# A change to a kernel

A Trainium2 kernel in raw Bass. Each change is traced through the code before it is run; then its result is given, and at the end why.

## The inputs

From the reference program:

~~~python
D_MODEL = 2048
BATCH = 1
SEQ = 512
DEPTH = 2
DEC_BATCH = 8
DEC_SEQ = 8
PAST_LEN = 2048
PAGE_SIZE = 128
D_A = D_MODEL // 2
HD_A = 64
N_Q_A = D_A // HD_A
N_KV_A = 4
GROUP_A = N_Q_A // N_KV_A
WINDOW = 128
D_B = D_MODEL // 2
DK_B = 128
DV_B = 128
H_B = D_B // DV_B
D_QKV_B = 2 * H_B * DK_B + H_B * DV_B
DN_CONV = 4
DN_CHUNK = 64
D_C = D_MODEL
CF_CONV = 31
N_EVEN = (DEPTH + 1) // 2
N_ODD = DEPTH // 2
D_IN_EVEN = N_Q_A * HD_A + 2 * N_KV_A * HD_A + D_A + D_QKV_B + 2 * H_B + D_B
D_IN_ODD = 3 * D_C
EPS = 1e-6
kernel_name = 'hybrid_swa_gdn_conformer_step'
_drawn_inputs = setup_inputs
def setup_inputs(seed: int = 0) -> dict:
    key = jax.random.key(seed)
    ks = jax.random.split(key, 24)
    f32 = jnp.float32
    def nrm(k, shape, scale):
        return jax.random.normal(k, shape, f32) * scale
    buf = min(WINDOW, PAST_LEN)
    dt = jnp.exp(jax.random.uniform(ks[12], (N_EVEN, H_B), f32, math.log(1e-3), math.log(1e-1)))
    return {
        'x_prompt': nrm(ks[0], (BATCH, SEQ, D_MODEL), 1.0),
        'x_sample': nrm(ks[1], (DEC_BATCH, DEC_SEQ, D_MODEL), 1.0),
        'cache_win_k': nrm(ks[2], (N_EVEN, DEC_BATCH, buf, N_KV_A, HD_A), 1.0),
        'cache_win_v': nrm(ks[3], (N_EVEN, DEC_BATCH, buf, N_KV_A, HD_A), 1.0),
        'state_dn': nrm(ks[4], (N_EVEN, DEC_BATCH, H_B, DK_B, DV_B), 0.1),
        'state_dn_conv': nrm(ks[5], (N_EVEN, DEC_BATCH, DN_CONV - 1, D_QKV_B), 1.0),
        'state_cf_conv': nrm(ks[6], (N_ODD, DEC_BATCH, CF_CONV - 1, D_C), 1.0),
        'norm_gain': 1.0 + nrm(ks[7], (DEPTH, D_MODEL), 0.02),
        'w_in_even': nrm(ks[8], (N_EVEN, D_MODEL, D_IN_EVEN), D_MODEL ** -0.5),
        'w_out_even': nrm(ks[9], (N_EVEN, D_A + D_B, D_MODEL), (D_A + D_B) ** -0.5),
        'attn_sinks': nrm(ks[10], (N_EVEN, N_Q_A), 0.5),
        'dn_conv_w': nrm(ks[11], (N_EVEN, DN_CONV, D_QKV_B), DN_CONV ** -0.5),
        'dn_a_log': jnp.log(jax.random.uniform(ks[13], (N_EVEN, H_B), f32, 1.0, 16.0)),
        'dn_dt_bias': dt + jnp.log(-jnp.expm1(-dt)),
        'dn_norm_gain': 1.0 + nrm(ks[14], (N_EVEN, DV_B), 0.02),
        'w_in_odd': nrm(ks[15], (N_ODD, D_MODEL, D_IN_ODD), D_MODEL ** -0.5),
        'w_out_odd': nrm(ks[16], (N_ODD, D_C, D_MODEL), D_C ** -0.5),
        'cf_conv_w': nrm(ks[17], (N_ODD, CF_CONV, D_C), CF_CONV ** -0.5),
        'cf_conv_b': nrm(ks[18], (N_ODD, D_C), 0.02),
        'cf_ln_gain': 1.0 + nrm(ks[19], (N_ODD, D_C), 0.02),
        'cf_ln_bias': nrm(ks[20], (N_ODD, D_C), 0.02),
        'final_norm_gain': 1.0 + nrm(ks[21], (D_MODEL,), 0.02),
    }
def setup_inputs(seed=0):
    import zlib
    import numpy as np
    out = dict(_drawn_inputs(seed))
    spreads = {}
    factors = {'attn_sinks': 32.622,
     'dn_norm_gain': 7.064,
     'cf_conv_b': 4.439,
     'cf_ln_gain': 31.198,
     'cf_ln_bias': 30.246,
     'final_norm_gain': 7.609}
    for name, (base, spread) in spreads.items():
        noise = np.random.default_rng([zlib.crc32(name.encode()), seed]).standard_normal(out[name].shape)
        drawn = base * np.exp(spread * noise) if base else spread * noise
        out[name] = jnp.asarray(drawn.astype(out[name].dtype))
    for name, factor in factors.items():
        out[name] = (out[name] * factor).astype(out[name].dtype)
    return out
~~~

## The kernel

This version passes the check below. Parts that the changes do not touch are left out, as marked.

~~~python
from contextlib import ExitStack
import numpy as np
import concourse.bass as bass
from concourse import mybir
F32 = mybir.dt.float32
F32R = mybir.dt.float32r
ALU = mybir.AluOpType
ACT = mybir.ActivationFunctionType
AX_X = mybir.AxisListType.X
P = 128
D = 2048
KT = D // P
NB, NT = 8, 8
SEQ = 512
NC = SEQ // P
NS = NB * NT
HP, HS = SEQ // 2, NS // 2
HALF = HP + HS
# ... lines 19 to 21 left out
EPS = 1e-6
CF = 31
CP = CF - 1
LEVELS, FIRST = 7, 3
# ... lines 26 to 34 left out
C_ID, C_TRI, C_ONE = 0, 128, 256
C_NEG = C_CAU = 384
C_LVL = C_CAU + 256
C_BLK = C_LVL + (LEVELS - FIRST) * 128
# ... lines 39 to 55 left out
class Steps:
    def __init__(self, sem, names):
        self.sem, self.names, self.index = sem, names, {n: i for i, n in enumerate(names)}
    def at(self, name, it=0):
        return it * len(self.names) + self.index[name] + 1
class Tally:
    def __init__(self, sem):
        self.sem, self.k = sem, 0
    def inc(self, ins):
        ins.then_inc(self.sem, 1)
        self.k += 1
# ... lines 67 to 85 stand in the diff
_groups = [["k_tok"], ["v_tok"], ["norm"], [], ["gram"], ["gcum"]] + [[]] * 7
SAMP_PLAN = [[(n, None) for n in g] for g in _groups] + [[] for _ in range(13, 48)]
for _g in range(H // 2):
    for _piece in range(4):
        SAMP_PLAN[10 + 8 * _g + _piece].append((ST_PIECES[_piece], _g))
    for _at, _n in ((2, ("tr", _g)), (3, ("u", _g)), (4, ("o", _g)), (5, ("ns", 2 * _g)),
                    (7, ("ns", 2 * _g + 1))):
        SAMP_PLAN[13 + 8 * _g + _at].append(_n)
SAMP_PLAN[46] = [("o_chan", None)]
ATT0 = 49
SATT0 = ATT0 + 3 * 16 - 1
SPE = counts([n if h is None else f"{n}{h}" for g in SAMP_PLAN for n, h in g])
SD = counts(["kg", "ssum", "vs", "dmask", "dmask2", "Mt", "Mtb", "attn", "mc", "solve", "Xt"]
            + [f"{s}{h}" for g in range(H // 2) for s, h in (("r", g), ("vp", g), ("o", g), ("S", 2 * g), ("S", 2 * g + 1))]
            + ["on"])
SA = counts(["sq", "decay"] + [f"{s}{g}" for g in range(H // 2) for s in ("ks", "q")] + ["osq"])
SP_ = counts(["gB", "nrm", "rn", "bn", "bp", "B"] + [f"vx{h}" for h in range(H)]
             + ["f1", "f2", "f3", "f4", "f5"])
SATT_PLAN = {1: "last_turn", 3: "last", 5: "scores", 11: "turn", 13: "turn_new", 16: "v_new0", 19: "weigh0", 22: "v_new1",
             25: "weigh1"}
# ... lines 106 to 114 stand in the diff
DVE_PLAN |= {30: ["on"]}
_at = {(n if h is None else f"{n}{h}"): i for i, g in enumerate(SAMP_PLAN) for n, h in g}
_at["low"] = _at["gcum"] + 3
_after = {"kg": "k_tok", "ssum": "norm", "vs": "v_tok", "dmask": "gcum", "dmask2": "gcum", "Mt": "gcum",
          "Mtb": "gcum", "attn": "gcum", "mc": "low", "solve": "low", "Xt": "low",
          "on": f"ns{H - 1}"}
_after |= {f"{s}{g}": f"{q}{g}" for g in range(H // 2) for s, q in (("r", "tr"), ("vp", "u"), ("o", "o"))}
_after |= {f"S{h}": f"ns{h}" for h in range(H)}
_aact = {"sq": "k_tok", "decay": "gcum", "osq": f"o{H // 2 - 1}"}
# ... lines 124 to 130 left out
SAMP_DVE, SAMP_ACT = by_slot(SD, _after), by_slot(SA, _aact)
LN_SQ = {3: range(0, 6), 4: range(6, 12), 5: range(12, 16)}
LN_Y = {7: (0, 1), 8: (2, 3), 9: (4, 5), 10: (6, 7), 11: (8, 9)} | {k + 2: (k,) for k in range(10, 13)}
LN_Y |= {15: (13, 14)}
SAD = counts(["bias0", "bias1", "bias2", "max", "max2", "neg", "sub", "den", "inv", "prob", "turned_new",
              "out0", "out1"])
# ... lines 137 to 143 stand in the diff
assert POOL_TAPS % 3 == 0
ZRING = 7
LOW_LAG = (2, 12, 2, 2)
HI_BASE = (0, 2 * KT, 3 * KT, 5 * KT)
LO_BASE = (0, KT, 3 * KT // 2, 5 * KT // 2)
SQ_BASE = {1: 2 * KT, 3: 3 * KT + 2}
SUM_BASE = {1: 0, 3: KT}
NORM_START, NORM_VG, NORM_LN, NORM_END = 0, 2, 4, 5
# ... lines 152 to 160 left out
def hybrid_step(nc, x, wt, w_ab, const, param, dn_prev, state_in, k_cache, v_cache, cf_prev,
# ... lines 162 to 164 left out
    with ExitStack() as ctx:
# ... lines 166 to 177 left out
        small = sb("small", [P, 464])
        arena = sb("arena", [P, 12076])
        acc = ctx.enter_context(nc.psum_tensor("acc", [P, 2, 2, 512], F32))
        gp = ctx.enter_context(nc.psum_tensor("gp", [P, 4, 512], F32))
        ident, tri, ones = cst[:, C_ID:C_ID + P], cst[:, C_TRI:C_TRI + P], cst[:, C_ONE:C_ONE + P]
# ... lines 183 to 189 left out
        def bank4(lo, n=1):
            return gp[:, lo:lo + n, :].rearrange("p b (c t) -> p (b c) t", t=P)
# ... lines 192 to 205 left out
        kqv = [kqv0, kqv1]
        kg = cut(SEQ).rearrange("p (c t) -> p c t", t=P)
        vs = cut(SEQ).rearrange("p (c t) -> p c t", t=P)
        attn = cut(SEQ).rearrange("p (c t) -> p c t", t=P)
# ... lines 210 to 218 left out
        fa = full[:, 0:8, :].rearrange("p k t -> p (k t)")
        dec = fa[:, 0:512].rearrange("p (c t) -> p c t", t=P)
        mt = fa[:, 512:1024].rearrange("p (c t) -> p c t", t=P)
        mtl = [fa[:, 1024 + 512 * i:1536 + 512 * i].rearrange("p (c t) -> p c t", t=P) for i in range(2)]
        g_row = fa[:, 2048:2560].rearrange("p (c t) -> p c t", t=P)
        g_turned = arena[0:H, 10364:10876]
        x_d, a1_d = (fa[:, 2560 + 256 * i:2816 + 256 * i].rearrange("p (c t) -> p c t", t=HP2) for i in range(2))
# ... lines 226 to 233 stand in the diff
        cw = [small[:, 40:52], small[:, 52:64]]
        ssum, nrm, rn = small[:, 64:72], small[:, 72:80], small[:, 80:88]
        bp, bn = small[:, 88:92], small[:, 92:96]
        osum, f_a, f_b = small[:, 96:100], small[:, 100:104], small[:, 104:108]
        mhalf = small[:, 108:124]
        dng = small[:, 124:125]
# ... lines 240 to 243 left out
        def tiny(n):
            nonlocal cb
            cb += n
            assert cb <= 296
            return sm4[:, cb - n:cb]
        nmax, esum, esink, dsink = ([tiny(4), tiny(4)] for _ in range(4))
        amax, nmax_s, esum_s, amax_s, dsink_s = tiny(4), tiny(8), tiny(8), tiny(8), tiny(8)
        sos, ssum_s, nrm_s, rn_s = tiny(8), tiny(16)[0:NS], tiny(16)[0:NS], tiny(16)[0:NS]
        bn_s, bp_s, fa_s, fb_s = (tiny(8)[0:NS] for _ in range(4))
# ... lines 253 to 259 stand in the diff
        wab_in, wab_scaled, ident_in = sem("wab_in"), sem("wab_scaled"), sem("ident_in")
        ab_copied, ab_out = sem("ab_copied"), sem("ab_out")
        sq_taken = sem("sq_taken")
        cst_in, par_in, prev_in = sem("cst_in"), sem("par_in"), sem("prev_in")
        raw_in = [sem("raw_in0"), sem("raw_in1")]
        whi_done, wlo_done = sem("whi_done"), sem("wlo_done")
# ... lines 266 to 275 left out
        pe_h, dve_h = Steps(sem("pe_head"), PE_HEAD), Steps(sem("dve_head"), DVE_HEAD)
        act_h, pool_h = Steps(sem("act_head"), ACT_HEAD), Steps(sem("pool_head"), POOL_HEAD)
        conv_tanh, conv_done = sem("conv_tanh"), sem("conv_done")
        conv_silu = sem("conv_silu")
# ... lines 280 to 313 left out
        v_tok = arena[:, 2304:3328].rearrange("p (c r d) -> p c r d", c=NC, r=2)
# ... lines 315 to 325 left out
        s0 = [a.rearrange("p (b d) -> p b d", b=NB) for a in
              (fa[:, 2304:3328], arena[:, 7424:8448], arena[:, 2304:3328], arena[:, 3328:4352])]
# ... lines 328 to 369 left out
        NORM_CHUNKS = [a * HALF + o_ for a in range(2) for o_ in (0, P, HALF - P)]
# ... lines 371 to 384 left out
        def _(sp):
# ... lines 386 to 391 left out
            for a in range(2):
# ... lines 393 to 398 left out
                if a == 0:
                    sp.dma_start(ident, const[:, C_ID:C_ID + P]).then_inc(ident_in, 16)
# ... lines 401 to 405 left out
            def sampled_state(h):
                if h == 0:
                    sp.wait_ge(dve_h.sem, dve_h.at("y", H - 1))
                    sp.wait_ge(state_out, 16 * H)
                    sp.wait_ge(dnc_stored, 16)
                if h == 2:
                    sp.wait_ge(samp_dve, SD["Xt"])
# ... lines 413 to 462 left out
        def _(pe):
# ... lines 464 to 507 left out
            def channel_sums(source, start, stop, chunks=range(6), sums=gp[:, 3, :]):
                for c in chunks:
                    lo = NORM_CHUNKS[c]
# ... lines 511 to 513 left out
            def spread_roots(norm, chunks=range(6)):
                pe.wait_ge(root_wide, norm + 1)
                for c in chunks:
                    lo = NORM_CHUNKS[c]
# ... lines 518 to 597 left out
            def gates_by_token():
                pe.wait_ge(ab_out, 1)
                pe.wait_ge(cst_in, 16)
                for c in range(NC):
                    pe.matmul(gp[:, 0, 16 * c:16 * c + 16], ab_t[:, c * P:(c + 1) * P], ab_sel, start=True, stop=True)
                pe.matmul(gp[0:NS, 0, 64:80], ab_t[:, SEQ:SEQ + NS], ab_sel, start=True, stop=True).then_inc(prep_pe, 1)
            def gate_sums():
# ... lines 605 to 607 left out
                pe.matmul(gp[:, 1, 80:144], ones[0:NS, :], gmask.rearrange("p h b -> p (h b)"), start=True, stop=True)
                for c in range(NC):
                    pe.matmul(gp[0:H, 2, c * P:(c + 1) * P], gates[:, :, KG, c], tri, start=True, stop=True)
                pe.matmul(gp[:, 1, 0:32], tri, gk, start=True, stop=True)
                pe.matmul(gp[:, 1, 32:64], ones, gk, start=True, stop=True)
# ... lines 613 to 615 left out
            def head_step(it, kb, name):
                kt, qt, vt = kqv[kb][:, 0, :], kqv[kb][:, 1, :], kqv[kb][:, 2, :]
                ck = lambda c: slice(c * P, (c + 1) * P)
                cd = lambda c: slice(c * HP2, (c + 1) * HP2)
                if name == "kv_tok":
                    pe.wait_ge(conv_silu, 3 * it + 3)
                    if not (isinstance(it, int) and it == 0):
                        pe.wait_ge(dve_h.sem, dve_h.at("y", it - 1))
                    else:
                        pe.wait_ge(prep, 4)
# ... lines 626 to 638 stand in the diff
                elif name[0] == "a":
                    l = int(name[1])
                    pe.wait_ge(pool_h.sem, pool_h.at(f"L{l}", it))
                    pe.wait_ge(dve_h.sem, dve_h.at("X" if l == FIRST else f"X{l - 1}", it))
                    for c in range(NC):
                        for h_ in diagonal if l < LEVELS - 1 else (upper,):
                            ins = pe.matmul(gp[h_, 1, cd(c)], mtl[l % 2][:, c, h_], x_d[:, c, :], start=True, stop=True)
                elif name[0] == "x":
                    l = int(name[1])
                    pe.wait_ge(act_h.sem, act_h.at(f"A{l}", it))
                    if l > FIRST:
                        pe.wait_ge(dve_h.sem, dve_h.at(f"T{l - 1}" if l - 1 in IN_BLOCKS else f"X{l - 1}", it))
                    if l < LEVELS - 1:
                        for c in range(NC):
# ... lines 653 to 656 left out
                        if l not in IN_BLOCKS:
                            for c in range(NC):
# ... lines 659 to 661 left out
                    else:
                        for c in range(NC):
                            ins = pe.matmul(gp[lower, 3, cd(c)], a1_d[:, c, :], xt[:, c, upper], start=True, stop=True)
                elif name == "o_chan":
                    pe.wait_ge(dve_h.sem, dve_h.at("on", it))
                    for c in range(NC):
                        ins = pe.transpose(gp[:, 0, ck(c)], on[:, c, :], ident)
                elif name[0:2] == "so":
                    c = int(name[2])
                    pe.wait_ge(dve_h.sem, dve_h.at(f"vp{c}", it))
                    pe.matmul(gp[:, 3, 0:P], kg[:, c, :], vp, start=True, stop=True)
                    ins = pe.matmul(gp[:, 0, 0:P], attn[:, c, :], vp, start=True, stop=True)
                elif name[0] == "s":
                    c = int(name[1])
                    pe.wait_ge(dve_h.sem, dve_h.at(f"o{c - 1}", it))
                    if c > 1:
                        pe.wait_ge(act_h.sem, act_h.at(f"q{c - 1}", it))
                    pe.matmul(gp[:, 0, 0:P], kt[:, ck(c)], st, start=True, stop=True)
                    ins = pe.matmul(gp[:, 1, 0:P], qt[:, ck(c)], st, start=True, stop=True)
                elif name[0] == "u":
                    c = int(name[1])
                    pe.wait_ge(dve_h.sem, dve_h.at(f"X{LEVELS - 1}" if c == 0 else f"r{c}", it))
                    ins = pe.matmul(gp[:, 2, 0:P], xt[:, c, :], vs[:, 0, :] if c == 0 else rr,
                                    start=True, stop=True)
                ins.then_inc(pe_h.sem, 1)
            def head_unit(hp, it=None, kb=0):
                for ti in range(4):
                    for e in range(8):
                        proj(2 * hp + (1 + ti) // 2, (1 + ti) % 2, e)
                        if 8 * ti + e == 0 and not (isinstance(it, int) and it == 0):
                            head_step(it - 1, 1 - kb, "o_chan")
                        if 8 * ti + e in PE_PLAN:
                            head_step(it, kb, PE_PLAN[8 * ti + e])
# ... lines 695 to 706 left out
            def samp_step(name, h=None):
                col = lambda h: slice((h % 4) * P, (h % 4 + 1) * P)
                sc = lambda h: slice(h * NS, (h + 1) * NS)
                if name == "k_tok":
                    pe.wait_ge(dve_h.sem, dve_h.at("y", H - 1))
                    pe.wait_ge(conv_silu, 3 * H)
                    for h in range(H):
                        ins = pe.transpose(gp[0:NS, h // 4, col(h)], samp[:, h, 0, :], ident)
                elif name == "v_tok":
                    pe.wait_ge(samp_dve, SD["kg"])
                    for h in range(H):
                        ins = pe.transpose(gp[0:NS, 2 + h // 4, col(h)], samp[:, h, 2, :], ident)
                elif name == "norm":
                    pe.wait_ge(samp_act, SA["sq"])
# ... lines 721 to 724 left out
                elif name == "gram":
                    pe.wait_ge(samp_dve, SD["ssum"])
# ... lines 727 to 729 left out
                elif name == "gcum":
                    pe.wait_ge(samp_dve, SD["vs"])
# ... lines 732 to 735 left out
                elif name in ST_PIECES:
# ... lines 737 to 739 left out
                    if piece == 0:
                        pe.wait_ge(samp_dve, SD["dmask"] if g == 0 else SD[f"vp{g - 1}"])
# ... lines 742 to 747 left out
                elif name == "tr":
                    pe.wait_ge(samp_act, SA[f"ks{h}"])
                    pe.wait_ge(samp_dve, SD[f"S{2 * h - 1}"] if h else SD["attn"])
# ... lines 751 to 893 left out
            def out_section(n0, turn):
# ... lines 895 to 898 left out
                norm = NORM_VG if turn == 1 else NORM_END
                half_tile(n0 + KT - 2, 0)
                half_tile(n0 + KT - 1, 0)
                half_tile(n0 + KT - 2, 1, ((3, lambda: half_sums(turn, 0)),
                                           (9, lambda: spread_roots(norm, HALF_CHUNKS[0]))))
# ... lines 904 to 936 left out
        def _(act):
            def copy(out, in_, scale=1.0):
                return act.activation(out, in_, ACT.Copy, scale=scale)
            def split_hi(m, s, half):
                act.wait_ge(raw_in[half], 32 * m + 16 * s)
                if not (isinstance(m, int) and m == 0):
# ... lines 943 to 966 left out
            def start_square(a, first, last):
                th = token_half(a)
                for k in range(first, last):
# ... lines 970 to 974 left out
                    act.activation(sqb4[k % 4][:, th], full[:, k, th], ACT.Square).then_inc(sq_done, 1)
# ... lines 976 to 981 left out
                start_square(1, 8 + k, 9 + k)
            half_split(0, 0, 8, 12)
            split_hi(1, 0, 0)
            half_split(0, 0, 12, KT)
            split_hi(1, 0, 1)
            half_split(0, 1, 0, KT)
# ... lines 988 to 1003 stand in the diff
                    for c in range(NC):
                        ins = act.activation(dec[:, c, :], dec[:, c, :], ACT.Exp, bias=hs[:, KNG, c:c + 1])
                elif name[0] == "A":
                    l = int(name[1])
                    act.wait_ge(pe_h.sem, pe_h.at(f"a{l}", it))
                    a_ = gp[:, 1, 0:NC * HP2].rearrange("p (c t) -> p c t", t=HP2)
                    if l in IN_BLOCKS:
                        ins = copy(a1_d, a_)
                    elif l < LEVELS - 1:
# ... lines 1013 to 1016 left out
                elif name[0] == "q":
                    c = int(name[1])
                    act.wait_ge(pe_h.sem, pe_h.at(f"s{c}", it))
                    ins = copy(qs, gp[:, 1, 0:P], hs[:, KEG, c:c + 1])
                elif name == "osq":
                    act.wait_ge(dve_h.sem, dve_h.at("o3", it))
                    for c in range(NC):
                        ins = act.activation(o_sq[:, c, :], o_tok[:, c, :], ACT.Square, accum_out=osum[:, c:c + 1])
                ins.then_inc(act_h.sem, 1)
            def evacuate_qkv(hp, j):
                m, s = 2 * hp + (1 + j) // 2, (1 + j) % 2
                tile_done(m, s)
                if not (isinstance(hp, int) and hp == 0 and j == 0):
# ... lines 1030 to 1037 left out
            def z_gate(hp):
                tile_done(2 * hp + 2, 0)
                act.wait_ge(conv_silu, 3 * hp + 3)
                act.activation(halves(conv_t), acc_of(0), ACT.Tanh, scale=0.5).then_inc(z_tanh, 1)
            def head_unit(hp, it=None, kb=0, convs=True):
                for ti in range(4):
                    for e in range(8):
                        next_split(2 * hp + (1 + ti) // 2, (1 + ti) % 2, e)
                        if it is not None:
                            for name in ACT_PLAN.get(8 * ti + e, ()):
                                head_act(it, kb, name)
# ... lines 1049 to 1056 left out
            def evacuate_kv(j):
                tile_done((N_KV + j) // 2, (N_KV + j) % 2)
                if j == 0:
                    act.wait_ge(conv_silu, 3 * H)
                    act.wait_ge(acc_free[0], 2 * H + 1)
                    act.wait_ge(last_taken, 3 * H)
                    act.wait_ge(pe_h.sem, pe_h.at("o_chan", H - 2))
# ... lines 1064 to 1089 left out
            def query(j):
# ... lines 1091 to 1094 left out
                if j == 0:
                    act.wait_ge(dve_h.sem, dve_h.at("y", H - 1))
                copy(full[:, j, :].rearrange("p (a c) -> p a c", a=2), acc_of((N_Q + j) % 2)) \
                    .then_inc(acc_free[(N_Q + j) % 2], 1)
            def samp_act_step(name):
                if name == "sq":
                    act.wait_ge(samp_dve, SD["kg"])
# ... lines 1102 to 1115 left out
                elif name == "osq":
                    act.wait_ge(samp_dve, SD[f"o{H // 2 - 1}"])
                    act.wait_ge(samp_pe, SPE[f"o{H // 2 - 1}"])
                    for h in range(H):
                        ins = act.activation(osq_s[:, h, :], o_s[:, h, :], ACT.Square,
                                             accum_out=sos[:, h:h + 1])
                ins.then_inc(samp_act, 1)
            def att_exp(u):
                c = (u // 2) % 4
                lo = 0 if c else P
                act.wait_ge(biased, u + 1)
                pr = prob[u % 2]
                for g in range(4):
                    act.activation(pr[:, g, lo:], pr[:, g, lo:], ACT.Exp, bias=nmax[u % 2][:, g:g + 1],
                                   accum_out=esum[u % 2][:, g:g + 1])
# ... lines 1131 to 1206 left out
            def out_section(n0, turn):
                def post(j, jp, first=False):
# ... lines 1209 to 1212 left out
                    act.activation(sqb[jp], full[:, j, :], ACT.Square).then_inc(sq_done, 1)
# ... lines 1214 to 1232 left out
            def post_half(n0, turn, j, a):
# ... lines 1234 to 1239 left out
                act.activation(sqb[j % 2][:, th], full[:, j, th], ACT.Square).then_inc(sq_done, 1)
# ... lines 1241 to 1303 left out
            for t in range(KT + 1):
# ... lines 1305 to 1316 left out
                for k in LN_SQ.get(t, ()):
# ... lines 1318 to 1320 left out
                    act.activation(sqb[k % 2], full[:, k, :], ACT.Square).then_inc(ln_sq, 1)
# ... lines 1322 to 1338 left out
        def _(dve):
# ... lines 1340 to 1343 left out
            def tt(out, a, b, op):
                return dve.tensor_tensor(out, a, b, op)
            def stt(out, a, scalar, b, op0, op1):
                return dve.scalar_tensor_tensor(out=out, in0=a, scalar=scalar, in1=b, op0=op0, op1=op1)
            def ts(out, a, s0_, s1_=None, op0=ALU.mult, op1=None):
                if s1_ is None:
                    return dve.tensor_scalar(out, a, s0_, None, op0)
                return dve.tensor_scalar(out, a, s0_, s1_, op0, op1)
# ... lines 1352 to 1362 left out
            def token_norm(norm, sums):
                dve.wait_ge(norm_sum, sums)
                ts(ms6, gp[:, 3, 0:6], 1.0 / D, EPS, MUL, ADD).then_inc(var_ready, 1)
                dve.wait_ge(root, norm + 1)
                dve.tensor_copy(r6_wide, per_row(r6, P)).then_inc(root_wide, 1)
            def half_variance(norm, sums, a):
                dve.wait_ge(norm_sum, sums)
                bank, lo = (a, HALF + 3 * a) if norm - a == NORM_START else (3, 3 * a)
                ts(ms6[:, 3 * a:3 * a + 3], gp[:, bank, lo:lo + 3], 1.0 / D, EPS, MUL, ADD).then_inc(var_ready, 1)
            def half_roots(norm, a):
                dve.wait_ge(root, norm + 1)
# ... lines 1374 to 1394 left out
            ts(lb, par[:, P_LNB:P_LNB + KT], 0.5).then_inc(halved, 1)
# ... lines 1396 to 1435 left out
            def gate_scalars():
# ... lines 1437 to 1440 left out
                order(ts(chan(KBETA), tb, 0.5, 0.5, MUL, ADD))
# ... lines 1442 to 1444 left out
            def gate_factors():
                dve.wait_ge(prep_pe, 2)
                gch = lambda lo: gp[:, 1, lo:lo + 32].rearrange("p (h c) -> p h c", h=H)
                for rows, c, gc, tot in ((slice(0, P), slice(0, 4), gch(0), gch(32)),
                                         (slice(0, NS), slice(4, 5), gp[0:NS, 1, 64:72].unsqueeze(2),
                                          gp[0:NS, 1, 72:80].unsqueeze(2))):
                    ts(gates[rows, :, KNG, c], gc, -1.0)
# ... lines 1452 to 1457 left out
            def gate_minus():
                dve.wait_ge(prep_act, 2)
                ts(gates[:, :, KNEG, :], gates[:, :, KEG, :], -1.0).then_inc(prep, 1)
            def conv_tap(hp, kb, j, tap):
                if tap == 0:
# ... lines 1463 to 1465 left out
                    if not (isinstance(hp, int) and hp == 0 and j == 0):
                        dve.wait_ge(conv_silu, 3 * hp + j)
                dst_s = conv_y[:, SEQ:SEQ + NS].rearrange("p (b t) -> p b t", b=NB)
                w = cw[kb][:, 4 * j + tap:4 * j + tap + 1]
                a_, b_ = cin_p[:, tap:tap + SEQ], cin_s[:, :, tap:tap + NT]
                if tap == 0:
                    order(ts(conv_y[:, 0:SEQ], a_, w))
                    order(ts(dst_s, b_, w))
# ... lines 1474 to 1482 left out
            def silu(hp, kb, j):
                dve.wait_ge(conv_tanh, 3 * hp + (j + 1))
                stt(kqv[kb][:, j, :], conv_t[:, 0:SEQ], 1.0, conv_y[:, 0:SEQ], ADD, MUL)
                stt(samp[:, hp, j, :], conv_t[:, SEQ:SEQ + NS], 1.0, conv_y[:, SEQ:SEQ + NS], ADD, MUL) \
                    .then_inc(conv_silu, 1)
# ... lines 1488 to 1495 left out
            def solve_blocks(z, mc, row, prod_):
                ids_ = per_group(cst[0:z.shape[0], C_BLK + 2 * P:C_BLK + 2 * P + BLOCK], z.shape[1])
                ins = tt(z, ids_, mc, SUB)
                for i in range(BLOCK - 2, 0, -1):
# ... lines 1500 to 1504 left out
                    order(tt(prod_[:, :, cols], row[:, :, cols], per_row(mc[:, :, i], BLOCK - 1 - i), MUL))
# ... lines 1506 to 1508 left out
            def head_dve(it, kb, name):
                pe_at = lambda n: dve.wait_ge(pe_h.sem, pe_h.at(n, it))
                col = lambda row, c: hs[:, row, c:c + 1]
                if name == "kg":
                    pe_at("kv_tok")
                    dve.wait_ge(pool_h.sem, pool_h.at("scalars", it))
                    ins = tt(kg, bank4(0), per_row(hs[:, KEK, 0:4], P), MUL)
                elif name == "dmask":
# ... lines 1517 to 1526 stand in the diff
                elif name == "Mt":
                    pe_at("gram")
                    dve.wait_ge(act_h.sem, act_h.at("decay", it))
                    dve.wait_ge(pool_h.sem, pool_h.at("bp", it))
                    for c in range(NC):
                        ins = stt(mt[:, c, :], gp[:, 2 + c // 2, (c % 2) * 256:(c % 2) * 256 + P], bp[:, c:c + 1],
                                  dec[:, c, :], MUL, MUL)
                elif name == "attn":
                    qk = gp[:, 2:4, :].rearrange("p b (c s t) -> p (b c) s t", s=2, t=P)[:, :, 1, :]
                    ins = tt(attn, qk, dec, MUL)
                elif name == "mc":
                    dve.wait_ge(pool_h.sem, pool_h.at("B", it))
                    ins = dve.tensor_reduce(mc_h, mtl[0].rearrange("p c (b j) -> p c j b", j=BLOCK), AX_X, ADD)
                elif name == "solve":
                    dve.wait_ge(dve_h.sem, dve_h.at("mc", it))
                    ins = solve_blocks(z_h, mc_h, row_h, prod_h)
                elif name == "Xt":
                    dve.wait_ge(dve_h.sem, dve_h.at("solve", it))
                    ins = tt(xt.rearrange("p c (b j) -> p c b j", j=BLOCK), blocks_wide(z_h, P),
                             blocks_mask(z_h, P), MUL)
                elif name == "X":
                    if isinstance(it, int) and it == 0:
                        for h_, other in (diagonal, diagonal[::-1]):
                            dve.memset(a1[h_, :, other], 0.0)
                    dve.wait_ge(dve_h.sem, dve_h.at("Xt", it))
                    for h_ in diagonal:
                        ins = dve.transpose(x_d[h_], xt[h_, :, h_])
                elif name[0] == "X":
                    l = int(name[1])
                    pe_at(f"x{l}")
                    new = lambda bank: gp[:, bank, 0:NC * HP2].rearrange("p (c t) -> p c t", t=HP2)
                    if l < LEVELS - 1:
                        part = half_blocks(x_d.rearrange("p c t -> p (c t)"), l, 0)
                        ins = tt(part, part, half_blocks(gp[:, 2, 0:NC * HP2], l, 0), SUB)
# ... lines 1561 to 1565 left out
                    else:
                        ins = ts(xt[lower, :, upper], new(3)[lower], -1.0)
                elif name[0] == "T":
                    dve.wait_ge(dve_h.sem, dve_h.at(f"X{name[1]}", it))
                    for h_ in diagonal:
                        ins = dve.transpose(xt[h_, :, h_], x_d[h_])
                elif name[0:2] == "vp":
                    c = int(name[2])
                    pe_at(f"u{c}")
                    ins = ts(vp, gp[:, 2, 0:P], bp[:, c:c + 1])
                elif name[0] == "S":
                    c = int(name[1])
                    pe_at(f"so{c}")
                    if c == 0:
                        if not (isinstance(it, int) and it == 0):
# ... lines 1581 to 1584 left out
                elif name[0] == "o" and name != "on":
# ... lines 1586 to 1588 left out
                    else:
                        dve.wait_ge(act_h.sem, act_h.at(f"q{c}", it))
                        ins = tt(o_tok[:, c, :], gp[:, 0, 0:P], qs, ADD)
                elif name[0] == "r":
                    c = int(name[1])
                    pe_at(f"s{c}")
                    ins = stt(rr, gp[:, 0, 0:P], col(KNEG, c), vs[:, c, :], MUL, ADD)
                elif name == "on":
                    dve.wait_ge(pool_h.sem, pool_h.at("f5", it))
                    ins = tt(on, o_tok, per_row(f_a, P), MUL)
                else:
                    pe_at("o_chan")
# ... lines 1601 to 1603 left out
                ins.then_inc(dve_h.sem, 1)
            def head_unit(hp, it=None, kb=0, convs=True):
                for ti in range(0 if hp else 1, 4):
                    for e in range(8):
                        if it is not None:
                            if 8 * ti + e == 0 and not (isinstance(it, int) and it == 0):
                                head_dve(it - 1, 1 - kb, "y")
# ... lines 1611 to 1629 left out
            def samp_dve_step(name):
                pe_at = lambda n: dve.wait_ge(samp_pe, SPE[n])
                own = lambda n: dve.wait_ge(samp_dve, SD[n])
# ... lines 1633 to 1642 left out
                elif name == "vs":
                    pe_at("v_tok")
                    dve.wait_ge(samp_pool, SP_["rn"])
# ... lines 1646 to 1653 left out
                elif name == "Mt":
                    pe_at("gram")
                    dve.wait_ge(samp_act, SA["decay"])
# ... lines 1657 to 1673 left out
                elif name == "on":
                    own(f"o{H // 2 - 1}")
                    dve.wait_ge(samp_pool, SP_["f5"])
# ... lines 1677 to 1703 left out
            def samp_out():
                dve.wait_ge(samp_pe, SPE["o_chan"])
# ... lines 1706 to 1710 left out
            def att_bias(u):
                r, c, jj = u // 8, (u // 2) % 4, u % 2
                lo = 0 if c else P
# ... lines 1714 to 1728 left out
            def att_probs(u):
                lo = 0 if (u // 2) % 4 else P
# ... lines 1731 to 1736 left out
                tt(pr, pr, per_row(esum[u % 2], 2 * P - lo), MUL).then_inc(probs, 1)
# ... lines 1738 to 1746 left out
            def samp_att(name):
                if name == "bias":
# ... lines 1749 to 1757 left out
                    ts(amax_s, amax_s, sink, None, ALU.max).then_inc(sa_dve, 1)
                    own("max2")
                    ts(nmax_s, amax_s, -1.0).then_inc(sa_dve, 1)
                    own("neg")
                    ts(dsink_s, nmax_s, sink, None, ADD).then_inc(sa_dve, 1)
# ... lines 1763 to 1784 left out
            own = lambda n_: dve.wait_ge(sa_dve, SAD[n_])
# ... lines 1786 to 2006 left out
        def _(pool):
# ... lines 2008 to 2011 left out
            def tt(out, a, b, op=ALU.mult):
                return pool.tensor_tensor(out, a, b, op)
            def copy(out, a):
                one = ones[0:a.shape[0], 0:1]
                return tt(out, a, (one if len(a.shape) == 2 else one.unsqueeze(2)).to_broadcast(list(a.shape)))
            def act_lo_odd(turn):
                for pos, k in list(enumerate(split_order(turn)))[1::2]:
# ... lines 2019 to 2024 left out
            order(pool.memset(eps_p2, EPS * P * P))
            def inverse_root(norm, cols=slice(0, 6)):
                pool.wait_ge(var_ready, norm + 1)
                tt(r6[:, cols], ms6[:, cols], mh[:, cols], ALU.pow).then_inc(root, 1)
# ... lines 2029 to 2057 left out
            def put_prev(hp, kb, j):
                if not (isinstance(hp, int) and hp == 0 and j == 0):
                    pool.wait_ge(conv_done, 3 * hp + j)
                if j == 0:
                    copy(cw[kb], dnw[:, hp, :])
# ... lines 2063 to 2072 left out
            def head_pool(it, name):
                own = lambda n: pool.wait_ge(pool_h.sem, pool_h.at(n, it))
                dv = lambda n: pool.wait_ge(dve_h.sem, dve_h.at(n, it))
                if name == "scalars":
                    if isinstance(it, int) and it == 0:
                        pool.wait_ge(prep, 4)
                    else:
                        pool.wait_ge(dve_h.sem, dve_h.at(f"o{NC - 1}", it - 1))
# ... lines 2081 to 2090 stand in the diff
                    own("bn")
                    ins = tt(bp, bn, nrm[:, 0:4])
                elif name == "B":
                    dv("Mt")
                    ins = tt(mtl[0], mt, per_group(cst[:, C_BLK:C_BLK + P], 4))
                elif name[0] == "L":
                    l = int(name[1])
                    dv("Mt" if l == 3 else "mc")
                    if l >= FIRST + 2:
                        pool.wait_ge(pe_h.sem, pe_h.at(f"a{l - 2}", it))
                    lo = C_LVL + (l - FIRST) * P
                    ins = tt(mtl[l % 2], mt, per_group(cst[:, lo:lo + P], 4))
                elif name == "f1":
                    pool.wait_ge(act_h.sem, act_h.at("osq", it))
                    ins = tt(f_a, osum, nrm[:, 4:8])
                elif name == "f2":
                    own("f1")
                    ins = tt(f_b, f_a, nrm[:, 4:8])
                elif name == "f3":
                    own("f2")
                    ins = tt(f_a, f_b, eps_p2[:, 0:4], ALU.add)
                elif name == "f4":
                    own("f3")
                    ins = tt(f_b, f_a, mh[:, 0:4], ALU.pow)
                else:
                    own("f4")
                    ins = tt(f_a, f_b, nrm[:, 4:8])
                ins.then_inc(pool_h.sem, 1)
            def head_unit(hp, it=None, kb=0, convs=True):
                for ti in range(4):
                    for e in range(8):
                        if it is not None:
                            for name in POOL_PLAN.get(8 * ti + e, ()):
                                head_pool(it, name)
                            if 8 * ti + e == 9 and it < H - 1:
                                pool.wait_ge(dve_h.sem, dve_h.at("dmask", it))
                                gate_row(it + 1)
                            if 8 * ti + e == 29:
                                pool.wait_ge(dve_h.sem, dve_h.at(f"S{NC - 1}", it))
# ... lines 2130 to 2138 left out
                        if convs and (ti == 0 or e == 5) and 8 * ti + e in (0, 13, 21):
                            put_prev(hp, 1 - kb, ti)
            head_unit(0, kb=1)
# ... lines 2142 to 2148 left out
            def samp_pool_step(name):
                own = lambda n: pool.wait_ge(samp_pool, SP_[n])
                kq = lambda ap, j: ap.rearrange("p (h s) -> p h s", s=2)[:, :, j]
                if name == "gB":
                    pool.wait_ge(dve_h.sem, dve_h.at("y", H - 1))
                    ins = copy(gB_s, per_row(gates[0:NS, :, KG, 4], NS))
                elif name == "nrm":
                    pool.wait_ge(samp_dve, SD["ssum"])
                    ins = tt(nrm_s, ssum_s, mh[0:NS, 0:16], ALU.pow)
                elif name == "rn":
                    own("nrm")
# ... lines 2160 to 2162 left out
                elif name == "bp":
                    own("bn")
# ... lines 2165 to 2175 left out
                elif name == "f1":
                    pool.wait_ge(samp_act, SA["osq"])
                    ins = tt(fa_s, sos, kq(nrm_s, 1))
                elif name == "f2":
                    own("f1")
                    ins = tt(fb_s, fa_s, kq(nrm_s, 1))
                elif name == "f3":
                    own("f2")
                    ins = tt(fa_s, fb_s, eps_p2[0:NS], ALU.add)
                elif name == "f4":
                    own("f3")
                    ins = tt(fb_s, fa_s, mh[0:NS, 0:8], ALU.pow)
                else:
                    own("f4")
# ... lines 2190 to 2201 left out
            pool.dma_start(win_v, v_tok[:, NC - 1].rearrange("p r d -> p (r d)")).then_inc(out_small, 16)
            pool.wait_ge(kc_in, 16)
            for r in range(2):
                pool.dma_start(win_k[r], kv[:, 2 * r, blk(NC - 1):blk(NC - 1) + P]).then_inc(out_small, 16)
# ... lines 2206 to 2402 left out
~~~

## The check

Each version is built for the chip and then run in the instruction-level simulator with its race detector on. The run must end, and the outputs must be finite and agree with the reference within bounds. A version can fail by a data race, a semaphore race, a deadlock, NaN or inf, wrong values, a read of memory that it has not written, or a refusal by the build. The simulator fills memory that was never written with NaN and refuses most reads of bytes that still belong to an earlier tile.

## Change 1, to the kernel above

~~~diff
--- before.py
+++ after.py
@@ -67,19 +67,19 @@
     def now(self):
         return self.k
 LV = range(FIRST, LEVELS)
-PE_HEAD = (["kv_tok", "norm", "gram"] + [f"{s}{i}" for i in LV for s in ("a", "x")]
+PE_HEAD = (["kv_tok", "gram"] + [f"{s}{i}" for i in LV for s in ("a", "x")]
            + ["u0", "so0"] + [f"{s}{c}" for c in range(1, NC) for s in ("s", "u", "so")] + ["o_chan"])
 IN_BLOCKS = range(FIRST, 5)
 assert LEVELS == 7
-DVE_HEAD = (["dmask", "ssum", "vs", "Mt", "attn", "kg", "mc", "solve", "Xt", "X"]
+DVE_HEAD = (["dmask", "ssum", "vs", "Mt", "attn", "kg", "qsum", "mc", "solve", "Xt", "X"]
             + [n for i in LV for n in [f"X{i}"] + [f"T{i}"] * (i in IN_BLOCKS)]
             + ["vp0", "S0", "o0"] + [f"{s}{c}" for c in range(1, NC) for s in ("r", "vp", "S", "o")]
             + ["on", "y"])
-ACT_HEAD = ["sq", "ksq", "decay"] + [f"A{i}" for i in LV] + [f"q{c}" for c in range(1, NC)] + ["osq"]
+ACT_HEAD = ["ksq", "qsq", "decay"] + [f"A{i}" for i in LV] + [f"q{c}" for c in range(1, NC)] + ["osq"]
 POOL_HEAD = (["scalars", "nrm", "rn", "bn", "bp", "B"] + [f"L{i}" for i in LV]
-             + ["f1", "f2", "f3", "f4", "f5"])
-PE_PLAN = {1: "kv_tok", 2: "norm", 3: "gram"}
-PE_PLAN |= {10 + i: n for i, n in enumerate(PE_HEAD[3:-1])}
+             + ["qnrm", "f1", "f2", "f3", "f4", "f5"])
+PE_PLAN = {1: "kv_tok", 3: "gram"}
+PE_PLAN |= {10 + i: n for i, n in enumerate(PE_HEAD[2:-1])}
 def counts(names):
     return {n: i + 1 for i, n in enumerate(names)}
 ST_PIECES = ("st_a", "st_b", "st_c", "st")
@@ -106,9 +106,9 @@
 SAP = counts(list(SATT_PLAN.values())[2:])
 SATT_ACT = {2: ["last"], 3: ["last_out"], 8: ["exp"], 12: ["turned"], 17: ["v_new0"], 23: ["v_new1"]}
 PE_AT = {n: i for i, n in PE_PLAN.items()}
-ACT_PLAN = {1: ["sq", "ksq"], 2: ["decay"]} | {PE_AT[f"a{i}"]: [f"A{i}"] for i in LV}
+ACT_PLAN = {1: ["ksq", "qsq"], 2: ["decay"]} | {PE_AT[f"a{i}"]: [f"A{i}"] for i in LV}
 ACT_PLAN |= {PE_AT[f"s{c}"]: [f"q{c}"] for c in range(1, NC)} | {29: ["osq"]}
-DVE_PLAN = {2: ["dmask", "ssum"], 3: ["vs", "Mt", "attn", "kg"], 5: ["mc", "solve", "Xt", "X"]}
+DVE_PLAN = {2: ["dmask", "ssum"], 3: ["vs", "Mt", "attn", "kg", "qsum"], 5: ["mc", "solve", "Xt", "X"]}
 DVE_PLAN |= {PE_AT[f"x{i}"]: [f"X{i}"] + [f"T{i}"] * (i in IN_BLOCKS) for i in LV} | {PE_AT["u0"]: ["vp0"], PE_AT["so0"]: ["S0", "o0"]}
 for _c in range(1, NC):
     DVE_PLAN |= {PE_AT[f"s{_c}"]: [f"r{_c}"], PE_AT[f"u{_c}"]: [f"vp{_c}"], PE_AT[f"so{_c}"]: [f"S{_c}", f"o{_c}"]}
@@ -137,7 +137,7 @@
 SAA = counts(["exp", "turned", "v_new0", "v_new1"])
 SATT_DVE = {5: "bias", 10: "prob", 14: "turned_new", 20: "out0", 26: "out1"}
 POOL_PLAN = {0: ["scalars"], 2: ["nrm", "rn", "bn", "bp"], 3: ["B"], 6: ["L3"], 7: ["L4"]}
-POOL_PLAN |= {PE_AT[f"a{l - 2}"] + 1: [f"L{l}"] for l in range(5, LEVELS)} | {29: ["f1", "f2", "f3", "f4", "f5"]}
+POOL_PLAN |= {PE_AT[f"a{l - 2}"] + 1: [f"L{l}"] for l in range(5, LEVELS)} | {28: ["qnrm"], 29: ["f1", "f2", "f3", "f4", "f5"]}
 DVE_TAPS = 16
 POOL_TAPS = CF - DVE_TAPS
 POOL_SUMS = POOL_TAPS - 1
@@ -226,8 +226,7 @@
         xt = fa[:, 3072:3584].rearrange("p (c t) -> p c t", t=P)
         lower, upper = slice(0, HP2), slice(HP2, P)
         diagonal = (lower, upper)
-        q_sq = fa[:, 3584:4096]
-        k_sq = fa[:, 4096:4608].rearrange("p (c t) -> p c t", t=P)
+        kq_sq = fa[:, 3584:4608].rearrange("p (c t) -> p c t", t=P)
         o_sq = fa[:, 4096:4608].rearrange("p (c t) -> p c t", t=P)
         on = fa[:, 3584:4096].rearrange("p (c t) -> p c t", t=P)
         hs = small[:, 0:35].rearrange("p (k c) -> p k c", k=7)
@@ -253,7 +252,7 @@
         egl_s = tiny(64).rearrange("p (h b) -> p h b", h=H)
         sos = sos[0:NS]
         eps_p2 = tiny(8)
-        ksum = tiny(4)
+        kqsum = tiny(8)
         mh = mhalf
         x_in = [[sem(f"x_in{a}_{i}") for i in range(8)] for a in range(2)]
         g_stored, g_in = sem("gate_rows_stored"), sem("gate_row_in")
@@ -626,13 +625,11 @@
                     for c in range(NC):
                         pe.transpose(gp[:, 0, ck(c)], kt[:, ck(c)], ident)
                     for c in range(NC):
-                        ins = pe.transpose(gp[:, 1, ck(c)], vt[:, ck(c)], ident)
-                elif name == "norm":
-                    pe.wait_ge(act_h.sem, act_h.at("sq", it))
+                        pe.transpose(gp[:, 1, ck(c)], vt[:, ck(c)], ident)
                     for c in range(NC):
-                        ins = pe.matmul(gp[:, 3, c:c + 1], q_sq[:, ck(c)], ones[:, 0:1], start=True, stop=True)
+                        ins = pe.transpose(gp[:, 3, ck(c)], qt[:, ck(c)], ident)
                 elif name == "gram":
-                    pe.wait_ge(dve_h.sem, dve_h.at("ssum", it))
+                    pe.wait_ge(act_h.sem, act_h.at("qsq", it))
                     for c in range(NC):
                         ins = pe.matmul(gp[:, 2 + c // 2, (c % 2) * 256:(c % 2) * 256 + 256], kt[:, ck(c)],
                                         kqv[kb][:, 0:2, ck(c)], start=True, stop=True)
@@ -988,16 +985,12 @@
             copy(halves(ab_t[:, 0:SEQ]), gp[:, 2:4, 0:HP])
             copy(halves(ab_t[:, SEQ:TOK]), gp[:, 2:4, HP:HALF]).then_inc(ab_copied, 1)
             def head_act(it, kb, name):
-                if name == "sq":
-                    act.wait_ge(conv_silu, 3 * it + 3)
-                    if not (isinstance(it, int) and it == 0):
-                        act.wait_ge(pe_h.sem, pe_h.at("o_chan", it - 1))
-                    ins = act.activation(q_sq, kqv[kb][:, 1, :], ACT.Square)
-                elif name == "ksq":
+                if name in ("ksq", "qsq"):
                     act.wait_ge(pe_h.sem, pe_h.at("kv_tok", it))
+                    bank, lo = (0, 0) if name == "ksq" else (3, 4)
                     for c in range(NC):
-                        ins = act.activation(k_sq[:, c, :], gp[:, 0, c * P:(c + 1) * P], ACT.Square,
-                                             accum_out=ksum[:, c:c + 1])
+                        ins = act.activation(kq_sq[:, lo + c, :], gp[:, bank, c * P:(c + 1) * P], ACT.Square,
+                                             accum_out=kqsum[:, lo + c:lo + c + 1])
                 elif name == "decay":
                     act.wait_ge(pool_h.sem, pool_h.at("scalars", it))
                     act.wait_ge(dve_h.sem, dve_h.at("dmask", it))
@@ -1517,10 +1510,11 @@
                     dve.wait_ge(g_in, 16 * (it + 1))
                     ins = tt(dec, g_row, per_group(negm, 4), ADD)
                 elif name == "ssum":
-                    pe_at("norm")
                     dve.wait_ge(act_h.sem, act_h.at("ksq", it))
-                    ts(ssum[:, 0:4], ksum, EPS, None, ADD)
-                    ins = ts(ssum[:, 4:8], gp[:, 3, 0:4], EPS, None, ADD)
+                    ins = ts(ssum[:, 0:4], kqsum[:, 0:4], EPS, None, ADD)
+                elif name == "qsum":
+                    dve.wait_ge(act_h.sem, act_h.at("qsq", it))
+                    ins = ts(ssum[:, 4:8], kqsum[:, 4:8], EPS, None, ADD)
                 elif name == "vs":
                     dve.wait_ge(pool_h.sem, pool_h.at("rn", it))
                     ins = tt(vs, bank4(1), per_row(rn[:, 0:4], P), MUL)
@@ -2081,10 +2075,13 @@
                     ins = copy(hs, gates[:, it])
                 elif name == "nrm":
                     dv("ssum")
-                    ins = tt(nrm, ssum, mh[:, 0:8], ALU.pow)
+                    ins = tt(nrm[:, 0:4], ssum[:, 0:4], mh[:, 0:4], ALU.pow)
                 elif name == "rn":
                     own("nrm")
-                    ins = tt(rn, ssum, nrm)
+                    ins = tt(rn[:, 0:4], ssum[:, 0:4], nrm[:, 0:4])
+                elif name == "qnrm":
+                    dv("qsum")
+                    ins = tt(nrm[:, 4:8], ssum[:, 4:8], mh[:, 0:4], ALU.pow)
                 elif name == "bn":
                     ins = tt(bn, hs[:, KBETA, 0:4], nrm[:, 0:4])
                 elif name == "bp":
~~~

### Trace

1. The hunks in order.
   - PE_HEAD loses `norm`. DVE_HEAD gains `qsum` after `kg`. ACT_HEAD becomes `ksq, qsq, decay`. POOL_HEAD gains `qnrm` before `f1`. PE_PLAN drops slot 2 and slices from 2.
   - ACT_PLAN slot 1 holds `ksq, qsq`; DVE_PLAN slot 3 ends with `qsum`.
   - POOL_PLAN gains 28: `qnrm`.
   - `q_sq` and `k_sq` become one `kq_sq`, fa columns 3584:4608.
   - `ksum = tiny(4)` becomes `kqsum = tiny(8)`.
   - PE: `kv_tok` also transposes q into gp bank 3; `norm` is gone; `gram` waits on ACT `qsq`.
   - ACT: `sq` and its two waits go; `ksq` reads bank 0 and `qsq` bank 3, with accumulators into `kqsum`.
   - DVE: `ssum` fills columns 0:4, `qsum` columns 4:8 of `ssum`.
   - Pool: `nrm` and `rn` cover 0:4; `qnrm` writes `nrm[:, 4:8]`.

2. Step counts. PE_HEAD was kv_tok, norm, gram, eight a/x steps, u0, so0, nine s/u/so steps, o_chan. `PE_HEAD[2:-1]` still starts at a3, so its 19 names fill slots 10 to 28, with so3 at 28. ACT issues ksq, qsq, decay, as its list says. DVE issues dmask, ssum, vs, Mt, attn, kg, qsum, mc, as its list says. Pool L5 falls at 11 and L6 at 13, so key 28 overwrites nothing, and qnrm precedes f1 as in POOL_HEAD. The `Steps` values agree with issue order.

3. Does the q transpose hit a live bank 3? For it = 3 the last user is so3 of head 2, `gp[:, 3, 0:P]`, read by DVE S3. kv_tok waits on `dve_h.at("y", it - 1)`, and y follows S3 in DVE_HEAD. For it = 0 it waits on `prep` 4 and `conv_silu` 3. The printed ACT reads `gp[:, 2:4, ...]` for `ab_t` precede `ab_copied`, and the head's tanh work behind conv_silu follows them on ACT. The printed uses are ordered.

4. Does gram overwrite what qsq reads? It writes banks 2 and 3 with start=True after `pe.wait_ge(act_h.sem, act_h.at("qsq", it))`. qsq is the only new reader of bank 3, so that line closes it. The lost wait on ssum had covered the old DVE read of `gp[:, 3, 0:4]`, which is gone. For it = 0, bank 2 held `gp[0:H, 2, ...]`. Its reader is not among the printed lines, so the removed transitive order through dmask and `g_in` cannot be fully checked there. No printed line shows a fault.

5. Can two engines meet in one bank? ACT reads bank 0 in ksq and DVE reads bank 0 in kg. ssum waits on ksq and precedes kg on DVE. vs reads bank 1 while ACT is in bank 3: different banks. Mt reads banks 2 and 3 after gram, hence after qsq. The Trainium skill's page on PSUM forbids simultaneous use of one bank and quadrant by two engines, and none of these pairs do that.

6. ACT lost the waits on `conv_silu` and `o_chan(it - 1)`. ksq now writes fa 3584:4096, the bytes of `on`, which PE reads in o_chan(it - 1). ksq waits for kv_tok(it), value it*len + 1, while o_chan(it - 1) is value it*len on the same semaphore. That closes it. qsq writes 4096:4608, shared with `o_sq`; the earlier osq is ACT's own write, and that same chain (osq, f5, on, o_chan) covers its completion. The later DVE write of `on` waits f5, after osq, after this head's ksq. Ordered.

7. Space. The printed tiny calls sum to 32 + 36 + 8 + 48 + 32 + 64 + 8 + 8 = 236, against an assert at 296. The starting `cb` and any later calls are left out, so the total cannot be formed; growth is four columns.

8. kqsum. ACT writes both halves and DVE reads them after waits on ksq and qsq. The next head's writes follow kv_tok(it + 1), which follows y(it), later on DVE than both reads. All eight columns are written before use.

9. Does DVE qsum(it + 1) overwrite `ssum[:, 4:8]` before qnrm(it) reads it? y(it) follows on(it), and on waits f5(it), whose Pool value exceeds qnrm(it). kv_tok(it + 1) waits y(it). Closed. The write of `nrm[:, 4:8]` by qnrm(it) follows the reads by f5(it - 1) through the same chain.

10. Who orders qnrm with its reader? qnrm, slot 28: `dv("qsum")`, then `tt(nrm[:, 4:8], ssum[:, 4:8], mh[:, 0:4], ALU.pow)`, then the increment of `pool_h.sem`. f1, slot 29: `pool.wait_ge(act_h.sem, act_h.at("osq", it))`, then `tt(f_a, osum, nrm[:, 4:8])`. Both run on Pool, and f1 has no `own("qnrm")`.

11. Could the osq wait carry the order? osq waits `dve_h.at("o3", it)`. o3 waits on so3 or act q3, which wait on vp3, s3, r3 and so on. The highest pool value in that chain is L6, needed by a6. L6 is below qnrm in POOL_HEAD. The first printed wait that reaches past qnrm is f2's `own("f1")`, after f1 has issued. For it = 0, a middle head and the last head the chain is the same.

12. Did the earlier code have this gap? There nrm wrote all eight columns at slot 2, and rn began with `own("nrm")`, so f1 far later was covered by a wait on Pool itself. The change moved the producer of columns 4:8 past that wait. Everywhere else the Pool chain waits: rn on nrm (which also covers bn), bp on bn, f2 on f1, f3 on f2, f4 on f3, f5 on f4.

13. Does Pool issue order suffice? The Trainium skill's GPSIMD page says that completion gates only what waits on the semaphore and does not hold back the next Pool instruction; its stale case is a read of partitions another core wrote. Here both instructions use the same partitions, so each core reads its own share, and on silicon the page's named danger is weaker. It states no guarantee for a dependent read without a wait, however. The kernel's f1-to-f5 chain uses these very partitions and waits at each link, as the detector needs. Lines 2130 to 2138 may hold Pool work near slot 28 and are left out; no printed wait fills the gap.

14. Weighing. Counts, PSUM banks, scratch overlap and accumulators are ordered by printed lines. The small space growth and the bank 2 reader at head 0 stay as minor unknowns. The fault expected first is the unordered write of `nrm[:, 4:8]` by qnrm and its read by f1 on Pool, present in head 0 on every schedule. The race detector is forecast to report it as a data race.

Verdict before the run: it fails with a data race (chance of passing: 17 in 100).

### Result

The version failed with a data race.

~~~text
RaceCondition: Single-core race (core 0)
READ(small) without proper synchronization with prior op WRITE(small) which is Pool instruction #75, but this READ is only synchronized with Pool instructions through #72.
Prior Instruction I-23802 :  PL TensorTensor wait:S[dve_head]>=7 out=[dt.float32@small_set+76:[[464, 128], [1, 4]]] in=[dt.float32@small_set+68:[[464, 128], [1, 4]], dt.float32@small_set+108:[[464, 128], [1, 4]]] op=AluOpType.pow  update:S[pool_head]++1
Current Instruction I-23804 :  PL TensorTensor wait:S[act_head]>=11 out=[dt.float32@small_set+100:[[464, 128], [1, 4]]] in=[dt.float32@small_set+96:[[464, 128], [1, 4]], dt.float32@small_set+76:[[464, 128], [1, 4]]] op=AluOpType.mult  update:S[pool_head]++1
~~~

## Trying a fix

Step 10 found this fault. The write to `small` at 76, four columns, is `qnrm` filling `nrm[:, 4:8]`; the read is `f1`, which waits only for `act_head` 11, `osq`. The repair supplies a wait for `qnrm` on `pool_head` before `f1` issues.

~~~diff
--- before.py
+++ after.py
@@ -2099,4 +2099,5 @@
                     ins = tt(mtl[l % 2], mt, per_group(cst[:, lo:lo + P], 4))
                 elif name == "f1":
+                    own("qnrm")
                     pool.wait_ge(act_h.sem, act_h.at("osq", it))
                     ins = tt(f_a, osum, nrm[:, 4:8])
~~~

`own("qnrm")` waits for the Pool count that `qnrm` itself posts, one slot before `f1`, so the write of `nrm[:, 4:8]` is complete and no cycle can form. No step count or space total changes, and f2 to f5 inherit the order. What remains is a fault that the first one hid, such as bank 2 at head 0, where the reader of the gate sums stands in left-out lines; that risk is small but real. Chance of passing: 82 in 100.

The patched version passed the check.

The run confirms that `own("qnrm")` orders the pair and that no second fault was hidden behind it in this check; it was not run on a chip. The patch cures the fault, keeps every part of the change, and gives up only that `f1` may issue before `qnrm` has completed. The doubt about bank 2 at head 0 rested on left-out lines.

## Why change 1 failed

The rule, which comes from the message, is that an earlier Pool write needs an explicit drain or a wait that reaches its increment, directly, through a later Pool count or through another engine, even for a reader on Pool. Before the change `rn`'s `own("nrm")` gave that for all eight columns. On a chip both instructions start at partition 0, so each Q7 core reads what it wrote; the Trainium skill's GPSIMD page names the hazard for partitions that a different core wrote.

The trace in hindsight. The forecast was right. Steps 10 and 11 decided it and hold: `f1` has no `own("qnrm")`, and on `pool_head` the `osq` wait reaches back only to `L6`. Steps 3, 4, 7 and 13 leaned on left-out lines, for early users of banks 2 and 3, for the starting `cb`, and for Pool work near slot 28. The failing run shows that nothing unseen ordered the pair, and the patched version's pass shows that the doubts about space and the gp banks bring no failure in this check.

To carry over. When a change splits a Pool instruction and moves part of its output to a later one, check each reader of that part for an explicit drain or a wait that reaches the new producer's increment, directly or through a later Pool count, even when reader and producer are both on Pool.
